# A change to a kernel

A Trainium2 kernel in raw Bass. Each change is traced through the code before it is run; then its result is given, and at the end why.

## The inputs

From the reference program:

~~~python
D_MODEL = 2048
BATCH = 1
SEQ = 256
DEPTH = 1
ATT_HEAD_DIM = 128
ATT_HEADS_PER_GROUP = 8
DILATION_GROUPS = ((128, 1), (512, 4), (2048, 16))
N_ATT_GROUPS = len(DILATION_GROUPS)
ATT_GROUP_WIDTH = ATT_HEADS_PER_GROUP * ATT_HEAD_DIM
ROPE_DIM = ATT_HEAD_DIM // 4
ROPE_THETA = 500000.0
ATT_BLOCK = 128
RET_HEADS = 8
RET_QK_DIM = D_MODEL // 16
RET_V_DIM = 2 * RET_QK_DIM
RET_CHUNK = 128
RET_ROT_BASE = 10000.0
N_EXPERT_GROUPS = 4
EXPERTS_PER_GROUP = 8
N_EXPERTS = N_EXPERT_GROUPS * EXPERTS_PER_GROUP
TOP_K = 2
EXPERT_HIDDEN = D_MODEL // 4
MOE_BLOCK = 128
ALPHA = (2.0 * DEPTH) ** 0.25
BETA = (8.0 * DEPTH) ** -0.25
LN_EPS = 1e-5
NEG_INF = -1e30
IN_SPLITS = (N_ATT_GROUPS * ATT_GROUP_WIDTH,) * 3 + (RET_HEADS * RET_QK_DIM,) * 2 + (RET_HEADS * RET_V_DIM,) * 2 + (D_MODEL,) * 2
IN_WIDTH = sum(IN_SPLITS)
kernel_name = "hybrid_dilated_attn_retention_hmoe_deepnorm"
_drawn_inputs = setup_inputs
def setup_inputs(seed: int = 0) -> dict:
    key = jax.random.key(seed)
    ks = jax.random.split(key, 17)
    f32 = jnp.float32
    L, D = DEPTH, D_MODEL
    nrm = lambda k, shape, scale: jax.random.normal(k, shape, f32) * scale
    return {
        "x": nrm(ks[0], (BATCH, SEQ, D), 1.0),
        "positions": jnp.broadcast_to(jnp.arange(SEQ, dtype=jnp.int32), (BATCH, SEQ)),
        "w_in": nrm(ks[1], (L, D, IN_WIDTH), D ** -0.5),
        "w_branch_attn": nrm(ks[2], (L, ATT_GROUP_WIDTH, D), ATT_GROUP_WIDTH ** -0.5),
        "w_branch_ret": nrm(ks[3], (L, RET_HEADS * RET_V_DIM, D), (RET_HEADS * RET_V_DIM) ** -0.5),
        "w_out": nrm(ks[4], (L, D, D), BETA * D ** -0.5),
        "ln1_scale": 1.0 + nrm(ks[5], (L, D), 0.02),
        "ln1_bias": nrm(ks[6], (L, D), 0.02),
        "w_group_router": nrm(ks[7], (L, D, N_EXPERT_GROUPS), D ** -0.5),
        "b_group_router": nrm(ks[8], (L, N_EXPERT_GROUPS), 0.01),
        "w_expert_router": nrm(ks[9], (L, N_EXPERT_GROUPS, D, EXPERTS_PER_GROUP), D ** -0.5),
        "b_expert_router": nrm(ks[10], (L, N_EXPERT_GROUPS, EXPERTS_PER_GROUP), 0.01),
        "w_expert_gate": nrm(ks[11], (L, N_EXPERTS, D, EXPERT_HIDDEN), D ** -0.5),
        "w_expert_up": nrm(ks[12], (L, N_EXPERTS, D, EXPERT_HIDDEN), D ** -0.5),
        "w_expert_down": nrm(ks[13], (L, N_EXPERTS, EXPERT_HIDDEN, D), BETA * EXPERT_HIDDEN ** -0.5),
        "ln2_scale": 1.0 + nrm(ks[14], (L, D), 0.02),
        "ln2_bias": nrm(ks[15], (L, D), 0.02),
    }
def setup_inputs(seed=0):
    import zlib
    import numpy as np
    out = dict(_drawn_inputs(seed))
    spreads = {}
    factors = {'b_group_router': 18.636, 'b_expert_router': 8.0, 'ln2_scale': 7.768, 'ln2_bias': 7.664}
    for name, (base, spread) in spreads.items():
        noise = np.random.default_rng([zlib.crc32(name.encode()), seed]).standard_normal(out[name].shape)
        drawn = base * np.exp(spread * noise) if base else spread * noise
        out[name] = __import__('jax').numpy.asarray(drawn.astype(out[name].dtype))
    for name, factor in factors.items():
        out[name] = (out[name] * factor).astype(out[name].dtype)
    return out
~~~

## The kernel

This version passes the check below. Parts that the changes do not touch are left out, as marked.

~~~python
import math
from contextlib import ExitStack
import numpy as np
import concourse.bass as bass
from concourse import mybir
F32 = mybir.dt.float32
F32R = mybir.dt.float32r
I32 = mybir.dt.int32
ALU = mybir.AluOpType
ACT = mybir.ActivationFunctionType
AX_X = mybir.AxisListType.X
P = 128
SEQ = 256
TOK = SEQ // P
D = 2048
KD = D // P
CH = 512
DH = 128
# ... lines 19 to 21 left out
HH = HEADS // 2
RV = 256
# ... lines 24 to 27 left out
NE, NGRP, EPG = 32, 4, 8
HID = 512
KH = HID // P
ROWS = 64
ASSIGN = SEQ * 2
MORE = ASSIGN // ROWS
ALPHA = 2.0 ** 0.25
# ... lines 35 to 53 left out
KT = 2
TPC = KD // KT
TILES = NC * TPC
# ... lines 57 to 65 left out
READ = {c: TPC * c + TPC - 1 + LAG for c in range(NC)}
# ... lines 67 to 71 left out
BR_TILES = (AW + RW) // P // KT
# ... lines 73 to 77 left out
NA = AW // P // KT
# ... lines 79 to 89 left out
KQ = 8
UNITS = 6
GU = 4
KB2 = KH // (UNITS - GU)
QS = KD // KQ
X_BANKS = 6
# ... lines 96 to 98 left out
ROUTER_AT = (3, 4, 5, 6, 7, 8, 9)
WR_LOADS = 1 + NGRP + 2 * 2 + 2
Z_TURN = {10: 0, 18: 1, 26: 2}
# ... lines 102 to 108 stand in the diff
C_INV = C_ID + P
NI = ROT_A + ROT_R
C_FIRST = C_INV + NI
C_TRI = C_FIRST
C_QS = C_TRI + P
C_KS = C_QS + 2 * TOK * HH
C_MASK = C_KS + 2 * TOK * HH
C_END = C_MASK + KEYS
R_IOTA = 0
R_U = R_IOTA + ASSIGN
R_ONE = R_U + P
R_E = R_ONE + P
R_P = R_E + NE
R_ROW = R_P + 1
R_ID = R_ROW + 1
# ... lines 124 to 158 left out
def build(nc, x, positions, w_in, w_branch_attn, w_branch_ret, w_out, ln1_scale, ln1_bias,
# ... lines 160 to 163 left out
    def at(name, kb, shape, dtype=F32):
        return nc.alloc_sbuf_tensor_at(name, [P, *shape], dtype, offset=base + int(kb * KB) // 32 * 32)
# ... lines 166 to 168 left out
    XH = at("XH", 0, [KD, SEQ], F32R)
    XL = at("XL", 16, [KD, SEQ], F32R)
# ... lines 171 to 173 left out
    GT = at("GT", 80, [2, 2, TOK, 2 * CH])
    QT = at("QT", 96, [NG, HH, SEQ])
    KTT = at("KTT", 108, [NG, HH, SEQ])
    VA = at("VA", 120, [NG, TOK, CH])
    QRT = at("QRT", 132, [HH, SEQ])
    KRT = at("KRT", 136, [HH, SEQ])
    VR = at("VR", 140, [2, TOK, CH])
    GR = at("GR", 148, [2, TOK, CH])
    OT = at("OT", 156, [HEADS, SEQ])
    RT = at("RT", 164, [2 * HEADS, SEQ])
    NAT = at("NAT", 180, [TOK, CH])
    TH = at("TH", 184, [TOK, CH])
    SM = at("SM", 188, [KEYS])
    PT = at("PT", 192.5, [KEYS])
    ST = at("ST", 188, [NG * P])
    RN = at("RN", 192.5, [TOK, RV])
    CST = at("CST", 197, [C_END])
    ON = at("ON", 203.2, [TOK, DH])
# ... lines 192 to 198 left out
    RS = at("RS", 206.85, [TOK])
    EPS = at("EPS", 207.75, [TOK])
    BST = at("BST", 206.9, [TOK, 6])
    MV = at("MV", 206.95, [TOK, 2])
# ... lines 203 to 205 left out
    XN = at("XN", 96, [TOK, D])
# ... lines 207 to 212 left out
    RH = at("RH", 0, [2 * HEADS, SEQ], F32R)
    RL = at("RL", 16, [2 * HEADS, SEQ], F32R)
    OH = at("OH", 132, [HEADS, SEQ], F32R)
    OL = at("OL", 140, [HEADS, SEQ], F32R)
    MT = at("MT", 164, [KD, SEQ])
    MH = at("MH", 0, [KD, SEQ], F32R)
    ML = at("ML", 16, [KD, SEQ], F32R)
# ... lines 220 to 229 stand in the diff
    WSG = at("WSG", 190, [4, 4 * NGRP])
    WRB = at("WRB", 190.25, [KD, NGRP + NE])
    LSN = at("LSN", 192.55, [2, KD])
# ... lines 233 to 247 stand in the diff
        small_kb[0] += max(4, int(np.prod(shape)) * 4 + 31) // 32 * 32 / KB + 32 / KB
# ... lines 249 to 262 stand in the diff
    V2 = small("V2", [TOK])
# ... lines 264 to 270 stand in the diff
    PA = small("PA", [NE])
    PB = small("PB", [NE])
    START = small("START", [NE])
# ... lines 274 to 294 stand in the diff
    HIT = at("HIT", 56, [2, SEQ])
    HITW = at("HITW", 58, [2, SEQ])
    GS = at("GS", 47, [SEQ], F32R)
# ... lines 298 to 305 left out
    PS = ctx.enter_context(nc.psum_tensor("PS", [P, 8, CH], F32))
    S0, S1, S2, TB = 4, 5, 6, 7
    PL = 2 * P
    PST, PNS = 0, NE
    def sem(name):
        return ctx.enter_context(nc.semaphore(name))
# ... lines 312 to 322 left out
    p_turned, pt_act, pt_dve, o_done, o_norm = (sem("p_turned"), sem("pt_act"), sem("pt_dve"),
                                                sem("o_done"), sem("o_norm"))
    r_scored, r_masked, r_done, r_stats, r_rstd, r_norm, r_turned, r_read = (
        sem("r_scored"), sem("r_masked"), sem("r_done"), sem("r_stats"), sem("r_rstd"),
        sem("r_norm"), sem("r_turned"), sem("r_read"))
    b_high, b_low, m_ready, m_turned, m_read = (sem("b_high"), sem("b_low"), sem("m_ready"),
                                                sem("m_turned"), sem("m_read"))
    y_read, xc_landed, z_done = sem("y_read"), sem("xc_landed"), sem("z_done")
    m_high, m_low = sem("m_high"), sem("m_low")
    rc_landed, wr_landed, ln_stats, ln_rstd, nmr_ready = (
        sem("rc_landed"), sem("wr_landed"), sem("ln_stats"), sem("ln_rstd"), sem("nmr_ready"))
# ... lines 334 to 352 stand in the diff
        sem("s1_landed"), sem("s2_landed"), sem("scaled"), sem("c_stats"), sem("c_rstd"),
        sem("rows_done"), sem("stored"))
    x_rows = x.rearrange("b (t p) d -> p (b t) d", p=P)
    out_rows = out.rearrange("b (t p) d -> p (b t) d", p=P)
    w_in_k = w_in.rearrange("l (k p) n -> p (l k) n", p=P)
    w_a_k = w_branch_attn.rearrange("l (k p) n -> p (l k) n", p=P)
    w_r_k = w_branch_ret.rearrange("l (k p) n -> p (l k) n", p=P)
    w_o_k = w_out.rearrange("l (k p) n -> p (l k) n", p=P)
# ... lines 361 to 368 stand in the diff
        eng.wait_ge(lo_done, tile + 1)
        eng.dma_start(RAW[:, i % RING], src).then_inc(raw_landed[i % RING], 16)
    def split_high(act, tile, i, turn):
        act.wait_ge(raw_landed[i % RING], (turn + i // RING) * 16 + 16)
        act.wait_ge(tile_used, tile + 1)
        act.activation(WH[:, i % RING], RAW[:, i % RING], ACT.Copy).then_inc(hi_done, 1)
# ... lines 375 to 378 left out
    def multiply_tile(pe, tile, i, high, low, k0, bank, first, last):
        pe.wait_ge(lo_done, tile + RING + 1)
        for j in range(KT):
            for t in range(TOK):
# ... lines 383 to 387 left out
                mm = pe.matmul(PS[:, bank + t], ls, wh, start=False, stop=end)
# ... lines 389 to 392 left out
    def _(sp):
# ... lines 394 to 410 left out
        def load_slot(item, expert, c):
            if c < GU:
                sp.wait_ge(gu_used, item * GU + c + 1)
                src = (gate_w, up_w)[c % 2]
                sp.dma_start(W[:, c], src[:, bass.ds(expert, 1), c // 2, :]
                             .rearrange("p e n -> p (e n)")).then_inc(w_landed[c], 16)
            else:
# ... lines 418 to 426 stand in the diff
                load_slot(item, expert, c)
        def load_down(item, expert):
            for c in range(GU, UNITS):
                load_slot(item, expert, c)
# ... lines 431 to 463 left out
        for n in range(OUT):
# ... lines 465 to 472 left out
            if n == 11:
                sp.wait_ge(m_turned, 8)
                sp.dma_start(RC[:], route_consts).then_inc(rc_landed, 16)
            if n in LATE:
                if n == 10:
                    sp.wait_ge(y_read, 8)
                load_slot(0, 0, LATE[n])
# ... lines 480 to 495 stand in the diff
                    sp.wait_ge(d_used, (NE + 1) * (UNITS - GU))
                    expert = sp.value_load(ITAB[0:1, bass.ds(i, 1)], min_val=0, max_val=NE - 1)
                    load_gate_up(i + NE, expert)
                    load_down(i + NE, expert)
        for n in range(2 * TOK):
            sp.wait_ge(rows_done, n + 1)
            t, c0 = n // 2, (n % 2) * 2 * CH
            sp.dma_start(out_rows[:, t, c0:c0 + 2 * CH], Z[:, t, c0:c0 + 2 * CH]).then_inc(stored, 16)
        sp.wait_ge(stored, 16 * 2 * TOK)
    @block.tensor
    def _(pe):
# ... lines 507 to 509 left out
        def keep_busy(bank, count, ones, zeros):
            for _ in range(count):
                pe.matmul(PS[:, bank], ones, zeros, start=True, stop=True)
# ... lines 513 to 515 left out
        def turn_x(b):
# ... lines 517 to 520 left out
            for k in (2 * b, 2 * b + 1):
                for t in range(TOK):
                    c0 = (k % 2) * SEQ + t * P
                    mm = pe.transpose(PS[:, 2 + b % X_BANKS, c0:c0 + P], XN[:, t, k * P:(k + 1) * P], ident)
# ... lines 525 to 532 left out
        def att_scores(half, h):
# ... lines 534 to 536 left out
            for t in range(TOK):
                n = (t + 1) * P
                for g in range(NG):
                    dst = PS[:, S0, g * P:g * P + n] if t == 0 else (
                        PS[:, S1:S2 + 1].rearrange("p b n -> p (b n)")[:, g * n:(g + 1) * n])
                    mm = pe.matmul(dst, QT[:, g, h, t * P:(t + 1) * P], KTT[:, g, h, 0:n],
                                   start=True, stop=True)
            mm.then_inc(scored, 1)
        def att_turn(half, h):
            pe.wait_ge(exped, half * HH + h + 1)
            for n in range(9):
                bank, col = (S0, n) if n < 3 else (S1 + (n - 3) // 4, (n - 3) % 4)
                mm = pe.transpose(PS[:, bank, col * P:(col + 1) * P], SM[:, n * P:(n + 1) * P], ident)
            mm.then_inc(p_turned, 1)
        def att_values(half, h):
# ... lines 552 to 554 left out
            for t in range(TOK):
                terms = [(g, k) for g in range(NG) for k in range(t + 1)]
                for n, (g, k) in enumerate(terms):
                    blk = g if t == 0 else 3 + 2 * g + k
                    mm = pe.matmul(PS[:, S0, t * P:(t + 1) * P], PT[:, blk * P:(blk + 1) * P],
# ... lines 560 to 638 left out
        for n in range(BR):
# ... lines 640 to 651 left out
            else:
                mm = multiply_tile(pe, T2 + n, n, RH, RL, KT * i, 2, i == 0, i == BR_TILES - NA - 1)
# ... lines 654 to 657 left out
        rid = RC[:, R_ID:R_ID + P]
        NR = NGRP + NE
        def turn_z(j, t):
            for b in range(4):
                mm = pe.transpose(PS[:, 6 + t, b * P:(b + 1) * P],
                                  Z[:, t, j * CH:(j + 1) * CH].rearrange("p (c b) -> p b c", b=4)[:, b], rid)
            mm.then_inc(zt_turned, 1)
        def logits_of(j, t):
            zt = ZT3[:, t] if j == 3 else ZTJ[t][:]
            for b in range(4):
                mm = pe.matmul(PS[:, 4 + t, 0:NR], zt[:, b * P:(b + 1) * P], WR[:, 4 * j + b],
                               start=j == 0 and b == 0, stop=j == 3 and b == 3)
            mm.then_inc(lg_sums, 1)
        for n in range(OUT):
# ... lines 672 to 682 left out
            mm = multiply_tile(pe, T3 + n, n, MH, ML, KT * i, out_pair(j), i == 0, i == TPC - 1)
# ... lines 684 to 703 left out
        upper, ones = RC[:, R_U:R_U + P], RC[:, R_ONE:R_ONE + P]
# ... lines 705 to 710 left out
        keep_busy(2, FILL, rid, RC[:, R_IOTA:R_IOTA + CH])
        pe.wait_ge(assigned, 1)
        pe.matmul(PS[:, 1, PL:PL + 2 * NE], upper, AC[:].rearrange("p t e -> p (t e)"), start=True, stop=False)
        pe.matmul(PS[:, 1, PL + NE:PL + 2 * NE], ones, AC[:, 0], start=False, stop=False)
        pe.matmul(PS[:, 1, PL:PL + 2 * NE], ones, CUM[:].rearrange("p t e -> p (t e)"), start=False,
                  stop=True).then_inc(placed, 1)
# ... lines 717 to 746 stand in the diff
                mm = pe.transpose(PS[:, 1, b * ROWS:(b + 1) * ROWS],
                                  HB[0:ROWS].rearrange("p (c b) -> p b c", b=KH)[:, b],
                                  RC[0:ROWS, R_ID:R_ID + ROWS])
            mm.then_inc(h_turned, 1)
        def turn_hidden_more(item):
            pe.wait_ge(h_ready, item + 1)
            for b in range(KH):
                mm = pe.matmul(PS[:, 1, b * ROWS:(b + 1) * ROWS],
                               HB[0:ROWS].rearrange("p (c b) -> p b c", b=KH)[:, b],
                               RC[0:ROWS, R_ID:R_ID + ROWS], start=True, stop=True)
            mm.then_inc(h_turned, 1)
        def down(item, blocks, first=False, last=False, more=False):
            slot = 0 if last else GU
            for b in blocks:
                if b == 0:
                    pe.wait_ge(ht_ready, item + 1)
# ... lines 763 to 769 stand in the diff
                        mm = pe.matmul(PS[m * ROWS:(m + 1) * ROWS, 2 + n], HT[:, b],
                                       W[:, slot + b // KB2, col:col + CH], start=b == 0,
                                       stop=b == KH - 1)
                if b % KB2 == KB2 - 1:
                    mm.then_inc(d_used, 1)
        def spread_rows(item, t):
            if t == 0:
                pe.wait_ge(g_ready, item + 1)
            for n in range(2):
                pe.wait_ge(added, item * 4 + (2 * t + n + 1))
                for part, y, ready in ((0, YH, y_act), (1, YL, y_dve)):
                    if t == 0:
                        pe.wait_ge(ready, item * 2 + (n + 1))
                    for m in range(2):
                        mm = pe.matmul(PS[:, 4 + 2 * n + m], GS[m * ROWS:(m + 1) * ROWS, t * P:(t + 1) * P],
# ... lines 785 to 819 stand in the diff
        spread_rows(NE - 2, 0)
        down(NE - 1, (2,), last=True)
        spread_rows(NE - 2, 1)
# ... lines 823 to 837 stand in the diff
    def _(act):
        act.sem_inc(tile_used, RING)
        act.sem_inc(sums_read, 1)
        act.sem_inc(turn_read, 1)
        def high_x(b):
            act.wait_ge(x_turned, b + 1)
            act.activation(XH[:, 2 * b:2 * b + 2].rearrange("p k n -> p (k n)"), PS[:, 2 + b % X_BANKS],
                           ACT.Copy).then_inc(x_high, 1)
        def read_chunk(half, c):
# ... lines 847 to 862 left out
            else:
                dst = GT[:, half:half + 1, g // 2, :, (g % 2) * CH:(g % 2 + 1) * CH]
                act.activation(dst.rearrange("p o t n -> p (o t) n"), src, ACT.Tanh,
                               scale=0.5).then_inc(sums_read, 1)
        def read_turn(half, n, kind, a, t):
            act.wait_ge(turned, half * NT + n + 1)
            if kind == "head":
                dst = OT[:, half * HH + a:half * HH + a + 1].rearrange("p o n -> p (o n)")
                src = PS[:, TB, 0:SEQ]
            else:
                kd, g, _, _ = CHUNKS[a]
                buf = {"qa": QT[:, g], "ka": KTT[:, g], "qr": QRT, "kr": KRT}[kd]
                dst = buf[:, :, t * P:(t + 1) * P]
# ... lines 876 to 946 left out
        for n in range(OUT):
# ... lines 948 to 954 left out
            if n in Z_COPY:
# ... lines 956 to 958 left out
                for t in range(TOK):
                    act.activation(ZTJ[t][:], PS[:, 6 + t], ACT.Copy).then_inc(zt_read, 1)
        for t in range(TOK):
# ... lines 962 to 987 stand in the diff
                           ACT.Copy).then_inc(ht_ready, 1)
# ... lines 989 to 1009 stand in the diff
        dve.memset(SM[:, 0:P + CH], 0.0).then_inc(warm_ready, 1)
        def angles(part):
            if part == 0:
# ... lines 1013 to 1053 left out
        def rotate(half, c):
# ... lines 1055 to 1059 left out
            def rows(tab, a, b):
# ... lines 1061 to 1066 left out
            last = dve.tensor_tensor(nat[:, :, :, 0:2 * n], nat[:, :, :, 0:2 * n], tmp[:, :, :, 0:2 * n],
# ... lines 1068 to 1183 left out
        NR = NGRP + NE
# ... lines 1185 to 1244 left out
        for t in range(TOK):
            last = dve.bn_aggr(MV1[:, t], BS1[:, t].rearrange("p j s -> p (j s)"))
# ... lines 1247 to 1259 left out
        def row(c0, n):
# ... lines 1261 to 1288 left out
        dve.tensor_tensor(LATER[:, 1], row(R_E, NE), over(IX[:, 1], NE), ALU.is_gt)
        dve.tensor_tensor(V2[:], V2[:], V1[:], ALU.subtract).then_inc(v_diff, 1)
        dve.drain()
        dve.tensor_tensor(AC[:], A[:, 0], A[:, 1], ALU.add)
        dve.tensor_tensor(LATER[:, 0], LATER[:, 0], LATER[:, 1], ALU.add)
        dve.drain()
# ... lines 1295 to 1307 stand in the diff
            dve.drain()
            dve.tensor_reduce(dst[:].rearrange("p n t -> p (n t)"),
                              PICK[:].rearrange("p n t e -> p (n t) e"), AX_X, ALU.add)
            dve.drain()
# ... lines 1312 to 1346 stand in the diff
        def prefix(dst, src):
            a, b = PA, PB
            dve.memset(a[:, 0:1], 0.0)
# ... lines 1350 to 1370 left out
        dve.tensor_tensor(PA[:], PA[:], RC[:, R_E:R_E + NE], ALU.subtract)
        dve.drain()
        dve.tensor_tensor(BLK[:], BLK[:], over_tiles(PA), ALU.mult)
        dve.drain()
        dve.tensor_tensor(BLK[:], BLK[:], row(R_E, NE), ALU.add)
        dve.drain()
# ... lines 1377 to 1382 stand in the diff
                for t in range(TOK):
                    last = dve.tensor_scalar(DIAG[:, f, TOK * n + t], ident, v[:, n, t:t + 1], None, ALU.mult)
        last.then_inc(diag_ready, 1)
        pidx = RC[:, R_P:R_P + 1]
        dve.tensor_scalar(PA[:], OVS[:], pidx, None, ALU.is_le)
        dve.tensor_scalar(PB[:], OVE[:], pidx, None, ALU.is_gt)
        dve.drain()
        dve.tensor_tensor(PA[:], PA[:], PB[:], ALU.mult)
        dve.drain()
        dve.tensor_tensor(PB[:], PA[:], RC[:, R_E:R_E + NE], ALU.mult)
# ... lines 1393 to 1406 stand in the diff
            dve.drain()
            dve.scalar_tensor_tensor(HB[0:ROWS], SG[0:ROWS], 0.5, PS[ROWS:2 * ROWS, 0], ALU.mult,
                                     ALU.mult).then_inc(h_ready, 1)
        def row_weights(item):
            dve.drain()
            dve.tensor_scalar(PBASE[:], PBASE[:], float(ROWS), None, ALU.add)
# ... lines 1413 to 1428 left out
        def add_rows(item, t):
            for n in range(2):
                dve.wait_ge(spread, item * 4 + (2 * t + n + 1))
                z = Z[:, t].rearrange("p (m n c) -> p n m c", m=2, n=2)[:, n]
                dve.tensor_tensor(z, PS[:, 4 + 2 * n:6 + 2 * n], z, ALU.add).then_inc(added, 1)
        def row_stats(t):
            dve.drain()
            for j in range(4):
                dve.bn_stats(BS2[:, t, j], Z[:, t, j * CH:(j + 1) * CH])
            dve.drain()
            dve.bn_aggr(MV2[:, t], BS2[:, t].rearrange("p j s -> p (j s)")).then_inc(c_stats, 1)
        dve.sem_inc(added, 2)
# ... lines 1441 to 1449 stand in the diff
        row_tokens(0)
# ... lines 1451 to 1456 stand in the diff
            row_tokens(i + 1)
        y_low(NE - 2)
        add_rows(NE - 2, 0)
        row_weights(NE - 1)
        add_rows(NE - 2, 1)
        row_tokens(NE - 1)
        y_low(NE - 1)
# ... lines 1464 to 1476 stand in the diff
            for t in range(TOK):
                row_stats(t)
        dve.wait_ge(s2_landed, 32)
        for t in range(TOK):
            for h in range(2):
                cols = slice(h * 2 * CH, (h + 1) * 2 * CH)
# ... lines 1483 to 1487 left out
            for h in range(2):
                cols = slice(h * 2 * CH, (h + 1) * 2 * CH)
# ... lines 1490 to 1492 left out
    def _(pool):
        pool.memset(EPS[:], LN_EPS)
        pool.drain()
        def rstd(var, tmp, dst, half_neg, wait, value, done):
            pool.wait_ge(wait, value)
            pool.tensor_tensor(tmp, var, EPS[:, 0:tmp.shape[1]], ALU.add)
            pool.drain()
            pool.tensor_tensor(dst, tmp, half_neg, ALU.pow).then_inc(done, 1)
        for half in range(2):
# ... lines 1502 to 1528 stand in the diff
    ctx.close()
_INS = ["x", "positions", "w_in", "w_branch_attn", "w_branch_ret", "w_out", "ln1_scale", "ln1_bias",
# ... lines 1531 to 1540 left out
    both = [(n, _np.ascontiguousarray(inputs[n])) for n in _INS] + [("first", first), ("route", route)]
# ... lines 1542 to 1548 left out
~~~

## The check

Each version is built for the chip and then run in the instruction-level simulator with its race detector on. The run must end, and the outputs must be finite and agree with the reference within bounds. A version can fail by a data race, a semaphore race, a deadlock, NaN or inf, wrong values, a read of memory that it has not written, or a refusal by the build. The simulator fills memory that was never written with NaN and refuses most reads of bytes that still belong to an earlier tile.

## Change 1, to the kernel above

~~~diff
--- before.py
+++ after.py
@@ -102,7 +102,7 @@
 Z_COPY = {n + 2: j for n, j in Z_TURN.items()}
 Z_LOGIT = {n + 4: j for n, j in Z_TURN.items()}
 CC_AT = 16
-FILL, FILL_SORT = 7, 5
+FILL, FILL_PLACES = 7, 1
 LATE = {10: 1, 13: 3, 16: 4, 19: 5}
 KEYS = NG * P + NG * SEQ
 C_ID = 0
@@ -220,10 +220,10 @@
     Z = at("Z", 180, [TOK, D])
     XC = at("XC", 176, [TOK, CH])
     W = at("W", 80, [UNITS, 8 * CH])
+    WODD = [at("GODD", 64, [8 * CH]), at("UODD", 16, [8 * CH])]
     ZTJ = [at(f"ZTJ{t}", 186 + 8 * t, [CH]) for t in range(TOK)]
-    ZT3 = at("ZT3", 36, [TOK, CH])
-    ZHL = at("ZHL", 4, [KD, 2, TOK, P], F32R)
-    XT = at("XT", 0, [KD, ASSIGN + ROWS])
+    ZT3 = at("ZT3", 32, [TOK, CH])
+    ZN = at("ZN", 0, [TOK, D])
     RC = at("RC", 196, [R_END])
     WR = at("WR", 199.75, [KD, NGRP + NE])
     WST = at("WST", 188, [4, NGRP, 4 * EPG])
@@ -233,15 +233,16 @@
     RCC = at("RCC", 192.7, [2, NGRP + NE])
     LSB = at("LSB", 202.05, [2, KD])
     BR_B = at("BR_B", 202.2, [NGRP + NE])
-    SEL = at("SEL", 60, [TOK, ASSIGN], F32R)
-    SELF = at("SELF", 48, [TOK, ASSIGN])
+    SEL = at("SEL", 200.5, [TOK, ROWS])
+    SELF = at("SELF", 201, [TOK, ROWS])
+    XG = at("XG", 60, [2 * CH])
     BS1 = at("BS1", 202.4, [TOK, 4, 6])
     MV1 = at("MV1", 202.6, [TOK, 2])
     VE1 = at("VE1", 202.65, [TOK])
     RSTD1 = at("RSTD1", 202.7, [TOK])
     NHF = at("NHF", 202.75, [TOK])
     NMR = at("NMR", 202.82, [TOK])
-    LOG = at("LOG", 52, [TOK, NGRP + NE])
+    LOG = at("LOG", 56, [TOK, NGRP + NE])
     small_kb = [202.88]
     def small(name, shape, dtype=F32):
         t = at(name, small_kb[0], shape, dtype)
@@ -249,14 +250,14 @@
         assert small_kb[0] < 207.7
         return t
     CC = small("CC", [2, NGRP + NE])
-    LOGB = at("LOGB", 53.5, [TOK, NGRP + NE])
+    LOGB = at("LOGB", 57.5, [TOK, NGRP + NE])
     G4 = small("G4", [TOK, NGRP])
     GMX = small("GMX", [TOK])
     GSUM = small("GSUM", [TOK])
     GOH = small("GOH", [TOK, NGRP])
     GIX = small("GIX", [TOK])
-    E32 = at("E32", 52.5, [TOK, NE])
-    E32B = at("E32B", 52.75, [TOK, NE])
+    E32 = at("E32", 56.5, [TOK, NE])
+    E32B = at("E32B", 56.75, [TOK, NE])
     T32 = small("T32", [TOK, NE])
     PICK = small("PICK", [2, TOK, NE])
     V1 = small("V1", [TOK])
@@ -264,7 +265,7 @@
     IX = small("IX", [2, TOK])
     WT = small("WT", [2, TOK])
     A = small("A", [2, TOK, NE])
-    LATER = at("LATER", 53, [2, TOK, NE])
+    LATER = at("LATER", 57, [2, TOK, NE])
     AC = small("AC", [TOK, NE])
     CUM = small("CUM", [TOK, NE])
     NS = small("NS", [NE])
@@ -274,21 +275,22 @@
     NOV = small("NOV", [NE])
     OVS = small("OVS", [NE])
     OVE = small("OVE", [NE])
-    RANK = at("RANK", 54, [TOK, NE])
+    RANK = at("RANK", 58, [TOK, NE])
     XPOS = small("XPOS", [2, TOK])
     YPOS = small("YPOS", [2, TOK])
-    BLK = at("BLK", 54.25, [TOK, NE])
-    VAL = small("VAL", [4])
-    ITAB = small("ITAB", [2 * MORE + 1 + NE], I32)
-    XE = at("XE", 36, [KD, ROWS])
+    YD = small("YD", [2, TOK])
+    BLK = at("BLK", 58.25, [TOK, NE])
+    VAL = small("VAL", [2])
+    ITAB = small("ITAB", [MORE + 1], I32)
+    XE = at("XE", 32, [2, KD, ROWS])
     TG = at("TG", 40, [HID])
     SG = at("SG", 42, [HID])
     HB = at("HB", 44, [HID])
     HT = at("HT", 46, [KH, ROWS])
     YH = at("YH", 48, [2 * CH], F32R)
     YL = at("YL", 52, [2 * CH], F32R)
-    S1B = at("S1B", 64, [D])
-    B1B = at("B1B", 72, [D])
+    S1B = at("S1B", 40, [D])
+    B1B = at("B1B", 48, [D])
     S2B = at("S2B", 64, [D])
     B2B = at("B2B", 72, [D])
     DIAG = at("DIAG", 56, [2, 2 * TOK, P])
@@ -334,19 +336,17 @@
     router_ready, cc_sums, cc_read, z3_done, zt_turned, zt_read, lg_sums = (
         sem("router_ready"), sem("cc_sums"), sem("cc_read"), sem("z3_done"), sem("zt_turned"), sem("zt_read"),
         sem("lg_sums"))
-    z_high, z_norm, z_low = sem("z_high"), sem("z_norm"), sem("z_low")
-    placed, counts_read, diag_ready, row_sums = (sem("placed"), sem("counts_read"), sem("diag_ready"),
-                                                 sem("row_sums"))
+    z_norm = sem("z_norm")
+    placed, diag_ready, row_sums, row_read = sem("placed"), sem("diag_ready"), sem("row_sums"), sem("row_read")
     g_max, g_exp, v_diff, v_exp, assigned, counted, val_ready, row_done, table_ready = (
         sem("g_max"), sem("g_exp"), sem("v_diff"), sem("v_exp"), sem("assigned"), sem("counted"),
         sem("val_ready"), sem("row_done"), sem("table_ready"))
-    sel_ready, xt_sums, xt_stored = sem("sel_ready"), sem("xt_sums"), sem("xt_stored")
-    starts_ready = sem("starts_ready")
+    sel_ready, gathered, xg_stored, xe_turned, xe_stored = (sem("sel_ready"), sem("gathered"), sem("xg_stored"),
+                                                            sem("xe_turned"), sem("xe_stored"))
     w_landed = [sem(f"w_landed{c}") for c in range(UNITS)]
+    wodd_landed = [sem(f"wodd_landed{c}") for c in range(2)]
     gu_used, d_used, w_ready = sem("gu_used"), sem("d_used"), sem("w_ready")
-    xe_ready, tanh_done, h_ready, h_turned, ht_ready = (
-        sem("xe_ready"), sem("tanh_done"), sem("h_ready"),
-        sem("h_turned"), sem("ht_ready"))
+    tanh_done, h_ready, h_turned, ht_ready = sem("tanh_done"), sem("h_ready"), sem("h_turned"), sem("ht_ready")
     y_act, y_dve, g_ready, spread, added = (sem("y_act"), sem("y_dve"), sem("g_ready"),
                                             sem("spread"), sem("added"))
     s1_landed, s2_landed, scaled, c_stats, c_rstd, rows_done, stored = (
@@ -361,8 +361,6 @@
     gate_w = w_expert_gate.rearrange("l e (j p k) h -> p (l e) j (k h)", p=P, k=KQ)
     up_w = w_expert_up.rearrange("l e (j p k) h -> p (l e) j (k h)", p=P, k=KQ)
     down_w = w_expert_down.rearrange("l e (p u b) d -> p (l e) u (b d)", u=UNITS - GU, b=KB2)
-    def by_place(row):
-        return row.rearrange("p (c k) -> p k c", k=KQ)
     def turn_index(kind, a, t=0):
         return next(n for n, (_, kd, b, u) in enumerate(TURNS) if (kd, b, u) == (kind, a, t))
     def load_tile(eng, tile, i, src):
@@ -418,9 +416,18 @@
                 sp.wait_ge(d_used, item * (UNITS - GU) + c - GU + 1)
                 sp.dma_start(W[:, c], down_w[:, bass.ds(expert, 1), c - GU, :]
                              .rearrange("p e d -> p (e d)")).then_inc(w_landed[c], 16)
+        def load_first(item, expert, odd):
+            for c, w in enumerate((gate_w, up_w)):
+                dst, landed = (WODD[c][:], wodd_landed[c]) if odd else (W[:, c], w_landed[c])
+                if not isinstance(item, int) or item > 1:
+                    sp.wait_ge(gu_used, (item - 1) * GU + (c + 1))
+                sp.dma_start(dst, w[:, bass.ds(expert, 1), 0, :].rearrange("p e n -> p (e n)")).then_inc(landed, 16)
+        def load_second(item, expert):
+            for c in (2, 3):
+                load_slot(item, expert, c)
         def load_last_down(expert):
+            sp.wait_ge(gu_used, (NE - 1) * GU + 2)
             for c in range(GU, UNITS):
-                sp.wait_ge(gu_used, NE * GU + c - GU + 1)
                 sp.dma_start(W[:, c - GU], down_w[:, expert, c - GU, :]).then_inc(w_landed[c - GU], 16)
         def load_gate_up(item, expert):
             for c in range(GU):
@@ -480,16 +487,24 @@
         sp.wait_ge(tile_used, T4 + RING)
         sp.dma_start(S1B[:], ln1_scale.broadcast_to((P, D))).then_inc(s1_landed, 16)
         sp.dma_start(B1B[:], ln1_bias.broadcast_to((P, D))).then_inc(s1_landed, 16)
-        load_gate_up(1, 1)
-        with sp.Fori(0, NE - 2) as i:
-            load_gate_up(i + 2, i + 2)
-            load_down(i + 1, i + 1)
+        load_first(1, 1, True)
+        load_first(2, 2, False)
+        load_second(1, 1)
+        def load_pair(i):
+            for n in range(2):
+                if n == 0 or not isinstance(i, int):
+                    load_first(2 * i + (n + 3), 2 * i + (n + 3), n == 0)
+                load_second(2 * i + (n + 2), 2 * i + (n + 2))
+                load_down(2 * i + (n + 1), (i + 1) * 2 if n else 2 * i + 1)
+        with sp.Fori(0, NE // 2 - 2) as i:
+            load_pair(i)
+        load_pair(NE // 2 - 2)
         load_last_down(NE - 1)
-        sp.wait_ge(scaled, 1)
+        sp.wait_ge(gu_used, NE * GU + 2)
         sp.dma_start(S2B[:], ln2_scale.broadcast_to((P, D))).then_inc(s2_landed, 16)
         sp.dma_start(B2B[:], ln2_bias.broadcast_to((P, D))).then_inc(s2_landed, 16)
         sp.wait_ge(table_ready, 1)
-        n_more = sp.value_load(ITAB[0:1, 2 * MORE:2 * MORE + 1], min_val=0, max_val=MORE)
+        n_more = sp.value_load(ITAB[0:1, MORE:MORE + 1], min_val=0, max_val=MORE)
         with sp.If(n_more > 0):
             with sp.Fori(0, MORE) as i:
                 with sp.If(i < n_more):
@@ -717,30 +732,39 @@
         pe.matmul(PS[:, 7, PST:PST + NE], ones, CUM[:, 0], start=True, stop=True)
         pe.matmul(PS[:, 7, PNS:PNS + NE], ones, AC[:, 0], start=True, stop=False)
         pe.matmul(PS[:, 7, PNS:PNS + NE], ones, AC[:, 1], start=False, stop=True).then_inc(counted, 1)
-        keep_busy(2, FILL_SORT, rid, RC[:, R_IOTA:R_IOTA + CH])
-        def sort_rows(k):
-            bank = 2 + k % 6
-            if k >= 6:
-                pe.wait_ge(xt_stored, k - 5)
-            elif bank == 7:
-                pe.wait_ge(counts_read, 1)
-            if k % KQ == 0:
-                pe.wait_ge(z_low, TOK * (k // KQ + 1))
+        keep_busy(2, FILL_PLACES, rid, RC[:, R_IOTA:R_IOTA + CH])
+        def gather(item):
+            pe.wait_ge(sel_ready, item * TOK + TOK)
             for t in range(TOK):
-                if k == 0:
-                    pe.wait_ge(sel_ready, t + 1)
-                for part in range(2):
-                    mm = pe.matmul(PS[:, bank], ZHL[:, k, part, t], SEL[:, t],
-                                   start=t == 0 and part == 0, stop=t == 1 and part == 1)
-            mm.then_inc(xt_sums, 1)
-        def gate_up(item, q, rows, more=False):
+                if isinstance(item, int) and item == 0:
+                    pe.wait_ge(z_norm, t + 1)
+                for n in range(2):
+                    for m in range(2):
+                        c0 = (2 * m + n) * CH
+                        mm = pe.matmul(PS[m * ROWS:(m + 1) * ROWS, 2 + n], SEL[:, t], ZN[:, t, c0:c0 + CH],
+                                       start=t == 0, stop=t == 1)
+            mm.then_inc(gathered, 1)
+        def turn_rows(item):
+            pe.wait_ge(xg_stored, item + 1)
+            for k in range(KQ):
+                mm = pe.transpose(PS[:, 4 + k // 4, k % 4 * P:(k % 4 + 1) * P],
+                                  XG[:].rearrange("p (c k) -> p k c", k=KQ)[:, k], rid)
+            mm.then_inc(xe_turned, 1)
+        def gate_up(item, q, rows, odd=False, more=False):
+            pe.wait_ge(xe_stored, item * QS + (q + 1))
             for m in range(2):
-                pe.wait_ge(w_landed[2 * q + m], item * 16 + (32 if more and q == 0 else 16))
+                if q:
+                    pe.wait_ge(w_landed[2 + m], item * 16 + 16)
+                elif odd:
+                    pe.wait_ge(wodd_landed[m], item * 8 + 8)
+                else:
+                    pe.wait_ge(w_landed[m], item * 16 - 14 * 16 if more else item * 8 + 16)
             for j in range(KQ):
                 k = KQ * q + j
                 for m in range(2):
+                    w = WODD[m][:] if odd and q == 0 else W[:, 2 * q + m]
                     mm = pe.matmul(PS[m * ROWS:(m + 1) * ROWS, 0], rows[:, k, 0:ROWS],
-                                   W[:, 2 * q + m, j * HID:(j + 1) * HID], start=k == 0, stop=k == KD - 1)
+                                   w[:, j * HID:(j + 1) * HID], start=k == 0, stop=k == KD - 1)
             mm.then_inc(gu_used, 2)
         def turn_hidden(item):
             for b in range(KH):
@@ -763,7 +787,7 @@
                     if not first:
                         pe.wait_ge(y_dve, item * 2)
                 if b % KB2 == 0:
-                    pe.wait_ge(w_landed[slot + b // KB2], item * 16 + (32 if last else 0 if more else 16))
+                    pe.wait_ge(w_landed[slot + b // KB2], (NE // 2 + 1) * 16 if last else item * 16 + (0 if more else 16))
                 for n in range(2):
                     for m in range(2):
                         col = (b % KB2) * D + (2 * m + n) * CH
@@ -785,35 +809,46 @@
                                        y[m * ROWS:(m + 1) * ROWS, n * CH:(n + 1) * CH],
                                        start=part == 0, stop=part == 1)
                 mm.then_inc(spread, 1)
-        for q in range(QS):
-            for k in range(KQ * q, KQ * q + KQ):
-                sort_rows(k)
-            pe.wait_ge(xt_stored, KQ * (q + 1))
-            gate_up(0, q, XT)
+        def take(item):
+            return XE[:, item % 2]
+        gather(0)
+        keep_busy(0, 1, rid, RC[:, R_IOTA:R_IOTA + CH])
+        turn_rows(0)
+        keep_busy(0, 2, rid, RC[:, R_IOTA:R_IOTA + CH])
+        gate_up(0, 0, take(0))
+        gather(1)
+        gate_up(0, 1, take(0))
+        turn_rows(1)
         pe.wait_ge(h_ready, 1)
-        pe.wait_ge(xe_ready, 2)
-        gate_up(1, 0, XE)
+        gate_up(1, 0, take(1), odd=True)
         turn_hidden(0)
+        gather(2)
         pe.wait_ge(diag_ready, 1)
         for f in range(2):
-            pe.matmul(PS[:, 4 + f], ones, DIAG[:, f].rearrange("p a n -> p (a n)"), start=True,
+            pe.matmul(PS[:, 6 + f], ones, DIAG[:, f].rearrange("p a n -> p (a n)"), start=True,
                       stop=True).then_inc(row_sums, 1)
+        gate_up(1, 1, take(1))
         pe.wait_ge(val_ready, 1)
+        pe.wait_ge(row_read, 2)
         pe.matmul(PS[0:1, 6, 0:MORE], VAL[:, 0:1], rid[:, 0:MORE], start=True, stop=True)
-        pe.matmul(PS[0:1, 6, MORE:2 * MORE], VAL[:, 1:2], rid[:, 0:MORE], start=True, stop=True)
-        pe.matmul(PS[0:1, 6, 2 * MORE:2 * MORE + 1], VAL[:, 2:3], rid[:, 0:1], start=True,
+        pe.matmul(PS[0:1, 6, MORE:MORE + 1], VAL[:, 1:2], rid[:, 0:1], start=True,
                   stop=True).then_inc(row_done, 1)
-        gate_up(1, 1, XE)
+        turn_rows(2)
         down(0, range(KH), first=True)
-        with pe.Fori(0, NE - 2) as i:
-            pe.wait_ge(h_ready, i + 2)
-            pe.wait_ge(xe_ready, i + 3)
-            gate_up(i + 2, 0, XE)
-            turn_hidden(i + 1)
-            spread_rows(i, 0)
-            gate_up(i + 2, 1, XE)
-            spread_rows(i, 1)
-            down(i + 1, range(KH))
+        with pe.Fori(0, (NE - 2) // 2) as pair_i:
+            for odd in range(2):
+                i = 2 * pair_i + odd
+                pe.wait_ge(h_ready, i + 2)
+                gate_up(i + 2, 0, take(odd), odd=odd == 1)
+                turn_hidden(i + 1)
+                spread_rows(i, 0)
+                gather(i + 3)
+                gate_up(i + 2, 1, take(odd))
+                pe.wait_ge(added, i * 4 + 3)
+                turn_rows(i + 3)
+                down(i + 1, range(KH))
+                pe.wait_ge(xe_stored, (i + 4) * QS)
+                spread_rows(i, 1)
         pe.wait_ge(h_ready, NE)
         turn_hidden(NE - 1)
         down(NE - 1, (0, 1), last=True)
@@ -823,15 +858,18 @@
         down(NE - 1, (3,), last=True)
         for t in range(TOK):
             spread_rows(NE - 1, t)
-        n_more = pe.value_load(ITAB[0:1, 2 * MORE:2 * MORE + 1], min_val=0, max_val=MORE)
+        n_more = pe.value_load(ITAB[0:1, MORE:MORE + 1], min_val=0, max_val=MORE)
         with pe.If(n_more > 0):
             with pe.Fori(0, MORE) as i:
                 with pe.If(i < n_more):
-                    pe.wait_ge(xe_ready, i + (NE + 1))
                     for q in range(QS):
-                        gate_up(i + NE, q, XE, more=True)
+                        gate_up(i + NE, q, take(0), more=True)
                     turn_hidden_more(i + NE)
+                    gather(i + (NE + 1))
+                    pe.wait_ge(added, (i + NE) * 4 + 2)
+                    turn_rows(i + (NE + 1))
                     down(i + NE, range(KH), more=True)
+                    pe.wait_ge(xe_stored, (i + (NE + 2)) * QS)
                     for t in range(TOK):
                         spread_rows(i + NE, t)
     @block.scalar
@@ -962,26 +1000,31 @@
             act.wait_ge(zt_turned, 3 * TOK + t + 1)
             act.activation(ZT3[:, t], PS[:, 6 + t], ACT.Copy).then_inc(zt_read, 1)
         act.wait_ge(nmr_ready, 1)
-        for j in range(QS):
-            cols = slice(j * KQ * P, (j + 1) * KQ * P)
-            for t in range(TOK):
-                act.activation(Z[:, t, cols], Z[:, t, cols], ACT.Identity, bias=NMR[:, t:t + 1],
-                               scale=RSTD1[:, t:t + 1]).then_inc(z_norm, 1)
-                act.wait_ge(z_norm, TOK * j + t + 1)
-                act.activation(ZHL[:, KQ * j:KQ * j + KQ, 0, t], by_place(Z[:, t, cols]),
-                               ACT.Copy).then_inc(z_high, 1)
+        for t in range(TOK):
+            act.activation(ZN[:, t], Z[:, t], ACT.Identity, bias=NMR[:, t:t + 1],
+                           scale=RSTD1[:, t:t + 1]).then_inc(z_norm, 1)
         act.wait_ge(g_max, 1)
         act.activation(G4[:], G4[:], ACT.Exp).then_inc(g_exp, 1)
         act.wait_ge(v_diff, 1)
         act.activation(V2[:], V2[:], ACT.Exp).then_inc(v_exp, 1)
         def hidden_tanh(item):
             act.wait_ge(gu_used, item * GU + 2 * GU)
+            if isinstance(item, int):
+                act.wait_ge(scaled, 1)
             act.activation(TG[0:ROWS], PS[0:ROWS, 0], ACT.Tanh, scale=0.5).then_inc(tanh_done, 1)
-        for k in range(KD):
-            act.wait_ge(xt_sums, k + 1)
-            act.activation(XT[:, k, 0:ASSIGN], PS[:, 2 + k % 6], ACT.Identity, bias=LSB[:, 1, k:k + 1],
-                           scale=LSB[:, 0, k:k + 1]).then_inc(xt_stored, 1)
-        hidden_tanh(0)
+        def rows_copy(item):
+            act.wait_ge(gathered, item + 1)
+            for n in range(2):
+                last = act.activation(XG[:, n * CH:(n + 1) * CH], PS[:, 2 + n], ACT.Copy)
+            last.then_inc(xg_stored, 1)
+        def rows_scaled(item, buf):
+            act.wait_ge(xe_turned, item + 1)
+            for j in range(QS):
+                for k in range(KQ):
+                    c0, at_k = k % 4 * P + j * ROWS, KQ * j + k
+                    last = act.activation(XE[:, buf, at_k], PS[:, 4 + k // 4, c0:c0 + ROWS], ACT.Identity,
+                                          bias=LSB[:, 1, at_k:at_k + 1], scale=LSB[:, 0, at_k:at_k + 1])
+                last.then_inc(xe_stored, 1)
         def hidden_copy(item):
             act.wait_ge(h_turned, item + 1)
             act.activation(HT[:].rearrange("p b n -> p (b n)"), PS[:, 1, 0:KH * ROWS],
@@ -989,21 +1032,36 @@
         def y_high(item):
             act.wait_ge(d_used, (item + 2) * (UNITS - GU))
             act.wait_ge(w_ready, item + 1)
+            if not isinstance(item, int) or item:
+                act.wait_ge(spread, item * 4)
             for n in range(2):
                 act.activation(YH[:, n * CH:(n + 1) * CH], PS[:, 2 + n], ACT.Copy,
                                scale=WROW[:, 0:1]).then_inc(y_act, 1)
-        with act.Fori(0, NE - 1) as i:
-            hidden_copy(i)
-            hidden_tanh(i + 1)
-            y_high(i)
+        def ahead(item, buf):
+            hidden_copy(item)
+            rows_copy(item + 2)
+            hidden_tanh(item + 1)
+            rows_scaled(item + 2, buf)
+            y_high(item)
+        rows_copy(0)
+        rows_scaled(0, 0)
+        rows_copy(1)
+        hidden_tanh(0)
+        rows_scaled(1, 1)
+        ahead(0, 0)
+        with act.Fori(0, NE // 2 - 1) as i:
+            ahead(2 * i + 1, 1)
+            ahead(2 * i + 2, 0)
         hidden_copy(NE - 1)
         y_high(NE - 1)
-        n_more = act.value_load(ITAB[0:1, 2 * MORE:2 * MORE + 1], min_val=0, max_val=MORE)
+        n_more = act.value_load(ITAB[0:1, MORE:MORE + 1], min_val=0, max_val=MORE)
         with act.If(n_more > 0):
             with act.Fori(0, MORE) as i:
                 with act.If(i < n_more):
                     hidden_tanh(i + NE)
                     hidden_copy(i + NE)
+                    rows_copy(i + (NE + 1))
+                    rows_scaled(i + (NE + 1), 0)
                     y_high(i + NE)
     @block.vector
     def _(dve):
@@ -1295,13 +1353,6 @@
         for t in range(TOK):
             last = dve.tensor_tensor(CUM[:, t], LATER[:, 0, 0], LATER[:, 0, 1], ALU.add)
         last.then_inc(assigned, 1)
-        def low_half(j):
-            ks, cols = slice(KQ * j, KQ * j + KQ), slice(j * KQ * P, (j + 1) * KQ * P)
-            for t in range(TOK):
-                dve.wait_ge(z_high, TOK * j + t + 1)
-                dve.tensor_tensor(ZHL[:, ks, 1, t], by_place(Z[:, t, cols]), ZHL[:, ks, 0, t].bitcast(F32),
-                                  ALU.subtract).then_inc(z_low, 1)
-        low_half(0)
         def pick(dst, src):
             for n in range(2):
                 dve.tensor_tensor(PICK[:, n], src, A[:, n], ALU.mult)
@@ -1312,35 +1363,23 @@
         dve.wait_ge(placed, 1)
         places = PS[:, 1, PL:PL + TOK * NE].rearrange("p (t e) -> p t e", t=TOK)
         pick(XPOS, places)
-        for t in range(TOK):
-            dve.tensor_scalar(SELF[:, t], RC[:, R_IOTA:R_IOTA + ASSIGN], XPOS[:, 0, t:t + 1], None, ALU.is_equal)
-            dve.drain()
-            dve.scalar_tensor_tensor(SEL[:, t], RC[:, R_IOTA:R_IOTA + ASSIGN], XPOS[:, 1, t:t + 1],
-                                     SELF[:, t], ALU.is_equal, ALU.add).then_inc(sel_ready, 1)
+        def select(at):
+            for t in range(TOK):
+                dve.tensor_scalar(SELF[:, t], RC[:, R_IOTA:R_IOTA + ROWS], at[:, 0, t:t + 1], None, ALU.is_equal)
+            dve.drain()
+            for t in range(TOK):
+                dve.scalar_tensor_tensor(SEL[:, t], RC[:, R_IOTA:R_IOTA + ROWS], at[:, 1, t:t + 1],
+                                         SELF[:, t], ALU.is_equal, ALU.add).then_inc(sel_ready, 1)
+        def select_next(item):
+            dve.drain()
+            dve.wait_ge(gathered, item)
+            dve.tensor_scalar(YD[:], YD[:], -float(ROWS), None, ALU.add)
+            dve.drain()
+            select(YD)
+        select(XPOS)
         dve.wait_ge(counted, 1)
         dve.tensor_copy(START[:], PS[:, 7, PST:PST + NE])
-        dve.tensor_copy(NS[:], PS[:, 7, PNS:PNS + NE]).then_inc(counts_read, 1)
-        low_half(1)
-        dve.drain()
-        dve.tensor_copy(ITAB[0:1, 2 * MORE + 1:2 * MORE + 1 + NE], START[0:1]).then_inc(starts_ready, 1)
-        dve.wait_ge(s1_landed, 32)
-        for t in range(TOK):
-            dve.scalar_tensor_tensor(Z[:, t], Z[:, t], ALPHA, S1B[:], ALU.mult, ALU.mult)
-        dve.drain()
-        for t in range(TOK):
-            last = dve.scalar_tensor_tensor(Z[:, t], B1B[:], ALPHA, Z[:, t], ALU.mult, ALU.add)
-        last.then_inc(scaled, 1)
-        dve.drain()
-        dve.wait_ge(g_exp, 1)
-        dve.tensor_reduce(GSUM[:], G4[:], AX_X, ALU.add)
-        dve.wait_ge(v_exp, 1)
-        dve.tensor_scalar(WT[:, 0], V2[:], 1.0, None, ALU.add)
-        dve.drain()
-        dve.tensor_tensor(WT[:, 0], WT[:, 0], GSUM[:], ALU.mult)
-        dve.drain()
-        dve.reciprocal(WT[:, 0], WT[:, 0])
-        dve.drain()
-        dve.tensor_tensor(WT[:, 1], WT[:, 0], V2[:], ALU.mult)
+        dve.tensor_copy(NS[:], PS[:, 7, PNS:PNS + NE])
         dve.drain()
         def over_tiles(v):
             return v[:, None, :].broadcast_to((P, TOK, NE))
@@ -1377,6 +1416,28 @@
         dve.scalar_tensor_tensor(BLK[:], BLK[:], float(ROWS), RANK[:], ALU.mult, ALU.add)
         dve.drain()
         pick(YPOS, BLK[:])
+        dve.tensor_copy(YD[:], YPOS[:])
+        select_next(1)
+        dve.wait_ge(s1_landed, 32)
+        for t in range(TOK):
+            dve.wait_ge(z_norm, t + 1)
+            dve.scalar_tensor_tensor(Z[:, t], ZN[:, t], ALPHA, S1B[:], ALU.mult, ALU.mult)
+        dve.drain()
+        for t in range(TOK):
+            last = dve.scalar_tensor_tensor(Z[:, t], B1B[:], ALPHA, Z[:, t], ALU.mult, ALU.add)
+        last.then_inc(scaled, 1)
+        dve.drain()
+        dve.wait_ge(g_exp, 1)
+        dve.tensor_reduce(GSUM[:], G4[:], AX_X, ALU.add)
+        dve.wait_ge(v_exp, 1)
+        dve.tensor_scalar(WT[:, 0], V2[:], 1.0, None, ALU.add)
+        dve.drain()
+        dve.tensor_tensor(WT[:, 0], WT[:, 0], GSUM[:], ALU.mult)
+        dve.drain()
+        dve.reciprocal(WT[:, 0], WT[:, 0])
+        dve.drain()
+        dve.tensor_tensor(WT[:, 1], WT[:, 0], V2[:], ALU.mult)
+        dve.drain()
         ident = RC[:, R_ID:R_ID + P]
         for f, v in enumerate((YPOS, WT)):
             for n in range(2):
@@ -1393,14 +1454,8 @@
         dve.drain()
         dve.tensor_reduce(VAL[:, 0:1], PB[:], AX_X, ALU.add)
         dve.drain()
-        dve.tensor_scalar(PB[:], OVS[:], pidx, -1.0, ALU.subtract, ALU.add)
-        dve.drain()
-        dve.scalar_tensor_tensor(PB[:], PB[:], -float(ROWS), START[:], ALU.mult, ALU.add)
-        dve.drain()
-        dve.tensor_tensor(PB[:], PB[:], PA[:], ALU.mult)
-        dve.drain()
-        dve.tensor_reduce(VAL[:, 1:2], PB[:], AX_X, ALU.add)
-        dve.tensor_reduce(VAL[:, 2:3], NOV[:], AX_X, ALU.add).then_inc(val_ready, 1)
+        dve.tensor_reduce(VAL[:, 1:2], NOV[:], AX_X, ALU.add).then_inc(val_ready, 1)
+        select_next(2)
         def hidden(item):
             dve.wait_ge(tanh_done, item + 1)
             dve.scalar_tensor_tensor(SG[0:ROWS], TG[0:ROWS], 1.0, PS[0:ROWS, 0], ALU.add, ALU.mult)
@@ -1441,9 +1496,10 @@
         hidden(0)
         for f, rows in enumerate((YPR, WTR)):
             dve.wait_ge(row_sums, f + 1)
-            dve.tensor_copy(rows[:], PS[:, 4 + f])
+            dve.tensor_copy(rows[:], PS[:, 6 + f]).then_inc(row_read, 1)
+        select_next(3)
         dve.wait_ge(row_done, 1)
-        dve.tensor_copy(ITAB[0:1, 0:2 * MORE + 1], PS[0:1, 6, 0:2 * MORE + 1]).then_inc(table_ready, 1)
+        dve.tensor_copy(ITAB[0:1, 0:MORE + 1], PS[0:1, 6, 0:MORE + 1]).then_inc(table_ready, 1)
         dve.tensor_scalar(PBASE[:], RC[:, R_ROW:R_ROW + 1], float(-ROWS), None, ALU.add)
         hidden(1)
         row_weights(0)
@@ -1451,6 +1507,7 @@
         with dve.Fori(0, NE - 2) as i:
             y_low(i)
             add_rows(i, 0)
+            select_next(i + 4)
             hidden(i + 2)
             row_weights(i + 1)
             add_rows(i, 1)
@@ -1464,13 +1521,14 @@
         for t in range(TOK):
             add_rows(NE - 1, t)
             row_stats(t)
-        n_more = dve.value_load(ITAB[0:1, 2 * MORE:2 * MORE + 1], min_val=0, max_val=MORE)
+        n_more = dve.value_load(ITAB[0:1, MORE:MORE + 1], min_val=0, max_val=MORE)
         with dve.If(n_more > 0):
             with dve.Fori(0, MORE) as i:
                 with dve.If(i < n_more):
                     hidden(i + NE)
                     row_weights(i + NE)
                     row_tokens(i + NE)
+                    select_next(i + (NE + 2))
                     y_low(i + NE)
                     for t in range(TOK):
                         add_rows(i + NE, t)
@@ -1502,27 +1560,9 @@
             for h in range(HH):
                 rstd(MV[:, :, 1], VE[:], RSTD[:], HALFN[:], r_stats, half * HH + h + 1, r_rstd)
         rstd(MV1[:, :, 1], VE1[:], RSTD1[:], NHF[:], ln_stats, 1, ln_rstd)
-        def take(item, row):
-            pool.tensor_copy(XE[:], XT[:, :, bass.ds(row, ROWS)]).then_inc(xe_ready, 1)
-        for q in range(4):
-            pool.wait_ge(xt_sums, 4 * (q + 1))
-            pool.memset(XT[:, 4 * q:4 * q + 4, ASSIGN:ASSIGN + ROWS], 0.0)
-        pool.drain()
-        pool.wait_ge(starts_ready, 1)
-        pool.wait_ge(xt_stored, KD)
-        pool.sem_inc(xe_ready, 1)
-        with pool.Fori(1, NE) as e:
-            row = pool.value_load(ITAB[0:1, bass.ds(e + (2 * MORE + 1), 1)], min_val=0, max_val=ASSIGN)
-            pool.wait_ge(gu_used, e * GU + GU)
-            take(e, row)
         pool.wait_ge(table_ready, 1)
-        n_more = pool.value_load(ITAB[0:1, 2 * MORE:2 * MORE + 1], min_val=0, max_val=MORE)
+        n_more = pool.value_load(ITAB[0:1, MORE:MORE + 1], min_val=0, max_val=MORE)
         with pool.If(n_more > 0):
-            with pool.Fori(0, MORE) as i:
-                with pool.If(i < n_more):
-                    row = pool.value_load(ITAB[0:1, bass.ds(i + MORE, 1)], min_val=0, max_val=ASSIGN)
-                    pool.wait_ge(gu_used, i * GU + (NE + 1) * GU)
-                    take(i + NE, row)
             pool.wait_ge(c_stats, 2 * TOK)
         for t in range(TOK):
             rstd(MV2[:, t:t + 1, 1], VE2[:, t:t + 1], RSTD2[:, t:t + 1], NHF[:, t:t + 1], c_stats, t + 1, c_rstd)
~~~

### Trace

1. Hunks in order.
   - FILL_PLACES replaces FILL_SORT.
   - WODD at 64 and 16; ZN at 0; ZT3 and the two-slot XE at 32; SEL/SELF at 200.5/201; XG at 60; S1B/B1B at 40/48. LOG, E32, LATER and RANK move to 56–58.5. YD is added; VAL and ITAB shrink.
   - Semaphores `gathered`, `xg_stored`, `xe_turned`, `xe_stored`, `row_read` and `wodd_landed` are added; `xe_ready`, `xt_*`, `z_high/low`, `counts_read` and `starts_ready` go.
   - SP loads q=0 weights into alternating buffers.
   - PE gathers (banks 2,3), turns (4,5), and moves DIAG to 6,7.
   - ACT writes ZN, copies XG and scales XE. DVE selects per item. Pool loses its takes.

2. Bytes. ZN is 2·2048·4 = 16 KB, 0–16. UODD is 16–32, XE 2·16·64·4 = 8 KB, 32–40, S1B/B1B 40–56, DIAG 56–60, XG 60–64, GODD 64–80. MH/ML held 0–32; the UODD load follows `sp.wait_ge(tile_used, T4 + RING)`, after PE's last tile, and ZN is written after `nmr_ready`. ZT3 shares XE, but rows_scaled(0) waits `xe_turned`, issued by PE after the logits.

3. SEL 200.5–201.5 lies in WR (199.75–202). WR's last readers are the router matmuls; DVE writes SEL only after `placed`, which follows them. R_END is partly unseen, but the printed RC fields end at 930·4 bytes, below 199.75.

4. S1B/B1B share bytes with TG, SG, HB, HT, GS, YH, YL. Could ACT write TG before DVE reads S1B? `if isinstance(item, int): act.wait_ge(scaled, 1)` holds hidden_tanh(0), and every later write to that range follows it. LOG..BLK under DIAG are consumed by DVE before `pick(YPOS, BLK[:])` and its drain.

5. Layout. The gather puts ZN column (2m+n)·512+c in XG[m·64+r, n·512+c], hence d = m·1024 + column. Turn k takes column 8c+k to partition c. The weights use `(j p k)`: d = j·1024 + 8p + k. rows_scaled reads column k%4·128 + j·64 of bank 4+k//4 into 8j+k. These agree. Outputs are [64,512] in one bank; halves m cover different quadrants, so each `start=t == 0` clears only its own bits.

6. Rows. Item 0 uses XPOS under iota 0..63, the same as expert 0's YPOS for ranks below 64. Item n uses YPOS−64n, through YD. A row with no token is zero, then finite bias. Rows of later experts picked by item 0 fall outside its YPOS block, so they receive no token's YPOS in the spread. SEL reuse: select_next(n) waits `gathered` ≥ n, so gather(n−1) has finished. YD's copy is followed by a drain at select_next's head.

7. Prologue run.
   - PE gather(0) waits sel_ready 2 and z_norm 1,2. ACT stores XG (xg_stored 1), PE turns, ACT scales (xe_stored 1,2), gate_up(0,0) takes gu_used 4→6 (the starting 4 is inferred from hidden_tanh's item·4+8).
   - DVE select_next(1) needs gathered 1; gather(1) needs sel_ready 4. Banks 2,3 are free because turn_rows(0) waited xg_stored 1.
   - gate_up(0,1) waits xe_stored 2, so turn_rows(1) may write 4,5.
   - ACT's rows_copy(1) needs gathered 2, already issued, then tanh(0) at gu_used 8. hidden(0) follows select_next(2), which needs gathered 2. No cycle.
   - gather(2) needs sel_ready 6, set before hidden(0). DIAG goes to 6,7, where START/NS were copied from 7 before `diag_ready`.
   - VAL's matmul waits `row_read` 2; DVE then needs gathered 3, issued. MORE+1 = 9 columns match ITAB. Does down(0) overwrite gather(2)? turn_rows(2) waited xg_stored 3, so the copy is done.

8. Could spread_rows(0,0) write bank 4 while ACT still reads the j=1 half of item 2? gate_up(2,0) waits only xe_stored 5. But spread waits y_act 1, and y_high(0) stands after rows_scaled(2,0) on ACT, which the Trainium skill's PSUM page calls strict FIFO. It closes there.

9. Loop, i=0: gate_up(2,0), turn_hidden(1), spread(0,0). gather(3) needs sel_ready 8, from select_next(3). Banks 2,3 were read by y_high/y_low, since spread waited y_act 2 and y_dve 2. Then `added` ≥ 3 (2 initial plus add n=0, whose DVE read covers 4,5), turn_rows(3), down(1), xe_stored 8, spread(0,1) with added 3,4. DVE's select_next(4) needs gathered 4, already issued before PE asks for hidden(2).

10. Spread(i,1) now follows down(i+1), so is YH overwritten early? y_high(i+1) waits `spread` ≥ 4(i+1), all of item i. YL is guarded by DVE's own add_rows(i,1). row_tokens(i+1), which presumably writes GS, also follows that add. For a middle i=9: PE waits xe_stored 26 before spread(9,1), covering both halves of item 12, and iteration 10 writes 4,5 with nothing pending.

11. Last trip i=29: gather(32) needs sel_ready 66; select_next(32) ran at i=28. select_next(33) waits gathered 33, given. ACT's ahead reaches 30 (i=14: 29, 30), hence rows 32 into buffer 0. xe_stored reaches 66, as PE waits. In the tail y_high(31) waits spread 124, reached after spread(30,1), before down's b=3; no cycle.

12. Weights. load_first(2) waits gu_used 5,6, item 0's q=0 end; item 3 waits 9,10, item 1's. Loop i=0..13 plus pair 14 load odd items to 31 and even to 30; load_second(31) and load_down(30) come last. w_landed[0]: 16 even loads, then the last down is the 17th: (16+1)·16 matches. load_last_down waits 126 = 4+120+2, item 30's q=0. wodd_landed for item 31 is 256 = 16·16. S2B over GODD waits 130, item 31's q=0. Each next load follows the PE consumption, so no landing count mixes two DMAs.
   - SP order: load_first(4) waits item 2's q=0, whose weights are loaded; load_down(1) stands earlier. No cycle.

13. Overflow. gate_up(32) waits w_landed[0] 288 = 18·16, slot 2 at 528 = 33·16, down at 512 = 32·16 with 31 earlier loads: all match. gather(33) needs sel_ready 68, from select_next(33). added 130 frees banks 4,5; DVE's select_next(34) needs gathered 34, issued after h_ready. xe_stored 68 precedes spread. Buffer 0 is rewritten only after gate_up(32).

14. Removed code. Pool's only readers of XT and ITAB starts are gone with their waits; table_ready and c_stats remain. New operands are fp32 SBUF to PE, PSUM to ACT/DVE, none to Pool. DVE reads ZN after `z_norm` and writes Z after ACT's read. FILL_SORT and by_place have no printed user left.

15. Weighing. Nothing printed fails. The riskiest access is the shared banks 4,5 between turned rows and spread sums, closed by `pe.wait_ge(xe_stored, (i + 4) * QS)` and `pe.wait_ge(added, i * 4 + 3)`, with the FIFO argument for i=0. The forecast is a pass; the residue is in unseen lines, such as initial increments and the tile buffers' placement.

Verdict before the run: it passes the check (chance of passing: 87 in 100).

### Result

The version passed the check. It also gave the right result on a Trainium2 chip.

## Why change 1 passed

A near version failed with a data race:

~~~text
PsumBankConflict: PSUM bank conflict (core 0): PE WRITE(PS) and the earlier DVE READ(PS) both use PSUM bank 0, partitions 0-31, and nothing orders them: the earlier instruction is DVE instruction #829 and engine PE is only synchronized with DVE instructions through #804.
Prior Instruction I-11016 : DVE TensorScalarPtr wait:S[tanh_done]>=1 out=[dt.float32@SG_163_set:[[512, 64], [1, 512]]] in=[dt.float32@TG_162_set:[[512, 64], [1, 512]], 1, dt.float32@PS_set:[[4096, 64], [1, 512]]] op0=AluOpType.add reverse0=False op1=AluOpType.mult reverse1=False apply_transpose=False is_tensor_scalar_addr=False is_scalar_tensor_tensor=True is_tensor_tensor_scan=False negate_second_output=False 
[cut]
~~~

From that version to this one:

~~~diff
--- before.py
+++ after.py
@@ -418,8 +418,8 @@
                              .rearrange("p e d -> p (e d)")).then_inc(w_landed[c], 16)
         def load_first(item, expert, odd):
-            if not isinstance(item, int) or item > 1:
-                sp.wait_ge(gu_used, (item - 1) * GU + 2)
             for c, w in enumerate((gate_w, up_w)):
                 dst, landed = (WODD[c][:], wodd_landed[c]) if odd else (W[:, c], w_landed[c])
+                if not isinstance(item, int) or item > 1:
+                    sp.wait_ge(gu_used, (item - 1) * GU + (c + 1))
                 sp.dma_start(dst, w[:, bass.ds(expert, 1), 0, :].rearrange("p e n -> p (e n)")).then_inc(landed, 16)
         def load_second(item, expert):
@@ -491,13 +491,13 @@
         load_first(2, 2, False)
         load_second(1, 1)
-        def load_pair(item):
+        def load_pair(i):
             for n in range(2):
-                if n == 0 or not isinstance(item, int):
-                    load_first(item + n + 1, item + n + 1, n == 0)
-                load_second(item + n, item + n)
-                load_down(item + n - 1, item + n - 1)
+                if n == 0 or not isinstance(i, int):
+                    load_first(2 * i + (n + 3), 2 * i + (n + 3), n == 0)
+                load_second(2 * i + (n + 2), 2 * i + (n + 2))
+                load_down(2 * i + (n + 1), (i + 1) * 2 if n else 2 * i + 1)
         with sp.Fori(0, NE // 2 - 2) as i:
-            load_pair(2 * i + 2)
-        load_pair(NE - 2)
+            load_pair(i)
+        load_pair(NE // 2 - 2)
         load_last_down(NE - 1)
         sp.wait_ge(gu_used, NE * GU + 2)
@@ -820,6 +820,6 @@
         gate_up(0, 1, take(0))
         turn_rows(1)
+        pe.wait_ge(h_ready, 1)
         gate_up(1, 0, take(1), odd=True)
-        pe.wait_ge(h_ready, 1)
         turn_hidden(0)
         gather(2)
~~~

The easiest break is PSUM bank 0 in the prologue. `gate_up(0, ...)` leaves its sums there; ACT reads them for the tanh, then both DVE instructions of `hidden(0)` read them, the second incrementing `h_ready`. `gate_up(1, 0, take(1), odd=True)` writes bank 0 again. This version puts `pe.wait_ge(h_ready, 1)` before it; the near version had that wait after it, before `turn_hidden(0)`.

The message shows the DVE read: waiting on `tanh_done`>=1, output SG, input PS, so `hidden(0)`'s first instruction. It names no PE instruction; likely the first matmuls of `gate_up(1, 0)`. Their `xe_stored` wait, 3, covers the tanh, since ACT runs `hidden_tanh(0)` before `rows_scaled(1, 1)`, but it does not cover DVE's reads in `hidden(0)`.

The PSUM page states the rule and the message confirms it: two engines must be kept apart per bank and 32-partition quadrant, or the chip raises PSUM_COLLISION. The loop has the same guard, `pe.wait_ge(h_ready, i + 2)`, before `gate_up(i + 2, 0, ...)`. The starting kernel also waited on `h_ready` before `gate_up(1, 0, XE)`. No chip run of the near version is shown. The `load_first` and `load_pair` edits do not touch this pair.

The trace in hindsight. The forecast rested on steps 7 to 13, whose recounted semaphore totals agree. The gap is bank 0: step 7 walks the prologue, yet never asks whether `gate_up(1, 0)` may overwrite sums that `hidden(0)` still reads, and never quotes `pe.wait_ge(h_ready, 1)`. Step 15 ranks banks 4 and 5 as riskiest, while the near version failed on bank 0. Step 7's starting `gu_used` of 4 was inferred, and step 10's `row_tokens` writing GS was a presumption about left-out lines. The pass settles for the simulator the doubt about initial increments and buffer placement, as far as the test's inputs reach them; whether the overflow trips ran is not shown.

To carry over. When a prologue is reordered around a reused PSUM bank, check before its next PE write that a wait covers every reader, the DVE ones as well as the ACT ones, since a semaphore from ACT does not order DVE's later reads.
